# A change to a kernel

A Trainium2 kernel in Tile for eight cores. Each change is traced through the code before it is run; then its result is given, and at the end why.

## The inputs

From the reference program:

~~~python
D_MODEL = 1024
BATCH = 1
SEQ = 1024
DEPTH = 1
D_MIX = D_MODEL
HEAD_DIM = 64
ATTN_WIDTH = D_MIX // 2
CONV_WIDTH = D_MIX - ATTN_WIDTH
N_HEADS = ATTN_WIDTH // HEAD_DIM
N_KV_HEADS = 2
GQA_GROUP = N_HEADS // N_KV_HEADS
KV_WIDTH = N_KV_HEADS * HEAD_DIM
N_CONV_GROUPS = CONV_WIDTH // HEAD_DIM
WINDOW = 128
CONV_K = 3
IN_WIDTH = ATTN_WIDTH + 2 * KV_WIDTH + 3 * CONV_WIDTH
N_KEYS = 128
N_EXPERTS = N_KEYS * N_KEYS
PEER_HEADS = 8
PEER_TOPK = 16
D_KEY = 256
D_HALF = D_KEY // 2
PEER_CHUNK = 128
EPS = 1e-6
NEG = -1e30
kernel_name = "hybrid_swa_sink_shortconv_peer_adaln"
_drawn_inputs = setup_float32
def setup_float32(seed: int = 0) -> dict:
    key = jax.random.key(0)
    ks = jax.random.split(key, 20)
    D = D_MODEL
    f32 = jnp.float32
    return {
        "x": jax.random.normal(ks[0], (BATCH, SEQ, D), f32),
        "c": jax.random.normal(ks[1], (BATCH, D), f32),
        "w_ada": jax.random.normal(ks[2], (D, 6 * D), f32) * D ** -0.5,
        "b_ada": jax.random.normal(ks[3], (6 * D,), f32) * 0.02,
        "norm1_g": 1.0 + 0.02 * jax.random.normal(ks[4], (D,), f32),
        "w_in": jax.random.normal(ks[5], (D, IN_WIDTH), f32) * D ** -0.5,
        "b_in": jax.random.normal(ks[6], (IN_WIDTH,), f32) * 0.02,
        "attn_sinks": jax.random.normal(ks[7], (N_HEADS,), f32) * 0.5,
        "conv_w": jax.random.normal(ks[8], (CONV_K, CONV_WIDTH), f32) * CONV_K ** -0.5,
        "attn_out_g": 1.0 + 0.02 * jax.random.normal(ks[9], (ATTN_WIDTH,), f32),
        "conv_out_g": 1.0 + 0.02 * jax.random.normal(ks[10], (CONV_WIDTH,), f32),
        "w_out": jax.random.normal(ks[11], (D_MIX, D), f32) * D_MIX ** -0.5,
        "b_out": jax.random.normal(ks[12], (D,), f32) * 0.02,
        "norm2_g": 1.0 + 0.02 * jax.random.normal(ks[13], (D,), f32),
        "w_query": jax.random.normal(ks[14], (D, PEER_HEADS * D_KEY), f32) * D ** -0.5,
        "peer_keys1": jax.random.normal(ks[15], (PEER_HEADS, N_KEYS, D_HALF), f32) * D_HALF ** -0.5,
        "peer_keys2": jax.random.normal(ks[16], (PEER_HEADS, N_KEYS, D_HALF), f32) * D_HALF ** -0.5,
        "peer_u": jax.random.normal(ks[17], (N_EXPERTS, D), f32) * D ** -0.5,
        "peer_v": jax.random.normal(ks[18], (N_EXPERTS, D), f32) * PEER_HEADS ** -0.5,
        "final_g": 1.0 + 0.02 * jax.random.normal(ks[19], (D,), f32),
    }
def setup_float32(seed=0):
    import zlib
    import numpy as np
    out = dict(_drawn_inputs(seed))
    spreads = {}
    factors = {'norm1_g': 2.99,
     'b_in': 2.671,
     'attn_sinks': 173.701,
     'attn_out_g': 14.636,
     'conv_out_g': 14.258,
     'b_out': 10.459,
     'norm2_g': 10.682,
     'final_g': 21.519}
    for name, (base, spread) in spreads.items():
        noise = np.random.default_rng([zlib.crc32(name.encode()), seed]).standard_normal(out[name].shape)
        drawn = base * np.exp(spread * noise) if base else spread * noise
        out[name] = __import__('jax').numpy.asarray(drawn.astype(out[name].dtype))
    for name, factor in factors.items():
        out[name] = (out[name] * factor).astype(out[name].dtype)
    return out
def setup_inputs():
    return {k: jnp.asarray(v).astype(jnp.bfloat16) for k, v in setup_float32(0).items()}
~~~

## The kernel

This version passes the check below. Parts that the changes do not touch are left out, as marked.

~~~python
from concourse import mybir
import concourse.bass as bass
BF = mybir.dt.bfloat16
F16 = mybir.dt.float16
F32 = mybir.dt.float32
I32 = mybir.dt.int32
ALU = mybir.AluOpType
ACT = mybir.ActivationFunctionType
AX = mybir.AxisListType
C8 = ("core_a", "core_b", "hbm")
RG = [list(range(8))]
BIG = 1e30
# ... lines 13 to 20 left out
class DmaPacer:
    def __init__(self, tc, depth):
        self.tc, self.depth, self.past = tc, depth, []
    def __call__(self, eng, out, in_):
        d = eng.dma_start(out=out, in_=in_)
        if len(self.past) >= self.depth:
            self.tc.add_manual_dep(
# ... lines 28 to 30 left out
                reason="pace",
            )
        self.past.append(d)
        return d
def kernel(tc, ins, outs):
    nc = tc.nc
    out = outs[0]
    x = ins["x"]
    v, s, g, pe = nc.vector, nc.scalar, nc.gpsimd, nc.tensor
    with (
        tc.sbuf_pool(name="const", bufs=1) as cp,
        tc.sbuf_pool(name="big", bufs=1) as bp_,
        tc.psum_pool(name="ps", bufs=4) as pp,
        tc.manual_schedule(engines={mybir.EngineType.PE, mybir.EngineType.Activation, mybir.EngineType.DVE, mybir.EngineType.Pool, mybir.EngineType.SP}),
    ):
        def pbig(shape, dt=F32):
            return pp.tile(shape, dt, name="pbig", tag="pbig", bufs=4)
        K = 1024
# ... lines 49 to 59 stand in the diff
            ib0=188 * K, ib1=188 * K + 256, cand=188 * K + 512, cand2=190 * K + 128, t16c=191 * K + 768,
            lists=192 * K + 256, pa0=193 * K, pa1=193 * K + 512, pb0=194 * K, pb1=194 * K + 256, gv=194 * K + 512, lT=195 * K,
            y=181 * K, fjunk=185 * K, yo=187 * K,
        )
        class BP:
            def tile(self, shape, dt, name, bufs=1):
                return bp_.tile(shape, dt, name=name, tag=name, bufs=bufs, offset=OFF[name])
        bp = BP()
        def psm(shape, dt=F32):
            return pp.tile(shape, dt, name="psm", tag="psm", bufs=4)
        def pbig(shape, dt=F32):
            return pp.tile(shape, dt, name="pbig", tag="pbig", bufs=4)
# ... lines 72 to 80 left out
        s.dma_start(out=rows0[0:8, :], in_=ins["c"][0, :].rearrange("(k p) -> k p", p=128))
        s.dma_start(out=rows0[8:14, :], in_=ins["b_ada"][:].rearrange("(k p) -> k p", p=128))
# ... lines 83 to 87 left out
        pace = DmaPacer(tc, 3)
        wada = bp.tile([128, 8, 768], BF, name="wada")
        w_ada_v = ins["w_ada"].rearrange("(k p) n -> p k n", p=128)
        for q in range(4):
            pace(nc.sync, wada[:, 2 * q : 2 * q + 2, :], w_ada_v[:, 2 * q : 2 * q + 2, :])
        flag = cp.tile([128, 1], F32, name="flag")
        nc.sync.dma_start(out=flag[:], in_=ftab[:, bass.ds(pid, 1)])
        rows = cp.tile([62, 128], BF, name="rows")
        def vrow(r0, n, src):
# ... lines 97 to 105 stand in the diff
        vrow(34, 4, ins["attn_out_g"][:].rearrange("(k p) -> k p", p=128))
        vrow(38, 4, ins["conv_out_g"][:].rearrange("(k p) -> k p", p=128))
        vrow(42, 8, ins["b_out"][:].rearrange("(k p) -> k p", p=128))
        bv = cp.tile([1, 128], BF, name="bv")
        g.dma_start(out=bv[:], in_=b_in[640:768].rearrange("(o n) -> o n", o=1))
        sinks = cp.tile([128, 8], BF, name="sinks")
        g.dma_start(out=sinks[:], in_=ins["attn_sinks"][:].partition_broadcast(128))
        win = bp.tile([128, 8, 2304], BF, name="win")
# ... lines 114 to 147 stand in the diff
        for t_ in (idb, idh, idf):
            v.tensor_scalar(out=t_[:], in0=jmp[:], scalar1=0.0, scalar2=None, op0=ALU.is_equal)
        onesb = cp.tile([128, 128], BF, name="onesb")
        v.memset(onesb[:], 1.0)
        halfs = cp.tile([128, 128], BF, name="halfs")
        v.memset(halfs[:], 0.0)
        v.memset(halfs[0:64, 0:64], 1.0)
        v.memset(halfs[64:128, 64:128], 1.0)
        mask = cp.tile([128, 256], BF, name="mask")
        v.tensor_scalar(out=mask[:, 128:256], in0=jmp[:], scalar1=0.0, scalar2=BIG, op0=ALU.is_gt, op1=ALU.mult)
        v.tensor_scalar(out=mask[:, 0:128], in0=jmp[:], scalar1=0.0, scalar2=BIG, op0=ALU.is_le, op1=ALU.mult)
        def rsqrt(out, in_, n, r=slice(0, 128)):
            s.activation(out=out, in_=in_, func=ACT.Ln, scale=1.0 / n, bias=epst[r, 0:1])
            s.activation(out=out, in_=out, func=ACT.Exp, scale=-0.5)
        vp0 = psm([128, 14], BF)
        pe.transpose(vp0[:], rows0[:], idb[0:14, 0:14])
        vc0 = cp.tile([128, 14], F32, name="vc0")
        v.tensor_copy(out=vc0[:], in_=vp0[:])
        cc = vc0[:, 0:8]
        t1 = cp.tile([128, 8], F32, name="t1")
# ... lines 168 to 177 stand in the diff
        for i, xt in enumerate((xo, xp)):
            junk = bp.tile([128, 1024], BF, name="junk")
            s.activation(out=junk[:], in_=xt[:], func=ACT.Square, accum_out=ss[:, i : i + 1])
        rsqrt(rs[:], ss[:], 1024)
        for i, xt in enumerate((xo, xp)):
            xn = bp.tile([128, 1024], F16, name="xn", bufs=2)
            v.tensor_scalar(out=xn[:], in0=xt[:], scalar1=rs[:, i : i + 1], scalar2=None, op0=ALU.mult)
            xns.append(xn)
        hps = [pbig([128, 4, 256], F16) for _ in range(2)]
# ... lines 187 to 205 stand in the diff
            iotab = cp.tile([128, 128], BF, name="iotab")
            g.iota(iotab[:], pattern=[[1, 128]], base=0, channel_multiplier=0, allow_small_or_imprecise_dtypes=True)
            iotai = cp.tile([128, 4, 128], I32, name="iotai")
# ... lines 209 to 216 left out
            vps = psm([128, 62], BF)
            pe.transpose(vps[:], rows[:], idb[0:62, 0:62])
            vc = cp.tile([128, 62], F32, name="vc")
            v.tensor_copy(out=vc[:], in_=vps[:])
            fbig = cp.tile([128, 1], F32, name="fbig")
            v.tensor_scalar(out=fbig[:], in0=flag[:], scalar1=BIG, scalar2=None, op0=ALU.mult)
            fnot = cp.tile([128, 1], F32, name="fnot")
            v.tensor_scalar(out=fnot[:], in0=flag[:], scalar1=-1.0, scalar2=1.0, op0=ALU.mult, op1=ALU.add)
            v.tensor_scalar(out=mask[:, 0:128], in0=mask[:, 0:128], scalar1=fbig[:, 0:1], scalar2=None, op0=ALU.max)
            nsink = cp.tile([128, 8], F32, name="nsink")
            v.tensor_scalar(out=nsink[:], in0=sinks[:], scalar1=-1.0, scalar2=None, op0=ALU.mult)
            cc_.wait_inc(cc_.sems[0], inc, acquire=[ada[:]])
        adf = ada[:].rearrange("p a b -> p (a b)")
        gs1 = cp.tile([128, 8], F32, name="gs1")
        v.scalar_tensor_tensor(out=gs1[:], in0=adf[:, 8:16], scalar=1.0, in1=vc[:, 0:8], op0=ALU.add, op1=ALU.mult)
# ... lines 232 to 238 stand in the diff
        gb = cp.tile([128, 8], F32, name="gb")
        v.tensor_tensor(out=gb[:], in0=adf[:, 16:24], in1=vc[:, 42:50], op=ALU.mult)
        xT = bp.tile([128, 8, 128], F32, name="xT")
        for k in range(8):
            s.activation(out=xT[:, k, :], in_=xTps[:, k, :], func=ACT.Identity, bias=gb[:, k : k + 1])
# ... lines 244 to 266 stand in the diff
            vo = kvps[:, 256 + 128 * t : 384 + 128 * t]
            for k in range(8):
                pe.matmul(vo, lhsT=hT[:, k, 128 * t : 128 * t + 128], rhs=win[:, k, 640:768], start=(k == 0), stop=False)
            pe.matmul(vo, lhsT=onesb[0:1, :], rhs=bv[0:1, :], start=False, stop=True)
        vv = bp.tile([128, 2, 128], F16, name="vv")
        s.copy(out=vv[:], in_=kvps[:, 256:512].rearrange("p (t n) -> p t n", t=2))
        banks = []
        for c2 in range(2):
            for b in range(2):
                sp = pbig([128, 2, 256])
# ... lines 277 to 296 stand in the diff
        def conv_mm(c):
            cu = psm([128, 512])
            for i in range(2):
                w0 = 1280 + 512 * i + 128 * c
                for k in range(8):
                    pe.matmul(cu[:, 130 * i : 130 * i + 130], lhsT=win[:, k, w0 : w0 + 128], rhs=hT[:, k, 126:256], start=(k == 0), stop=(k == 7))
            for k in range(8):
                w0 = 768 + 128 * c
                pe.matmul(cu[:, 260:388], lhsT=win[:, k, w0 : w0 + 128], rhs=hT[:, k, 128:256], start=(k == 0), stop=(k == 7))
            return cu
        def conv_z(c, cu):
            cg = bp.tile([128, 130], F32, name="cg", bufs=2)
            s.activation(out=cg[:], in_=cu[:, 0:130], func=ACT.Identity, bias=vc[:, 26 + c : 27 + c])
            v.scalar_tensor_tensor(out=z[:, c, :], in0=cu[:, 130:260], scalar=vc[:, 30 + c : 31 + c], in1=cg[:], op0=ALU.add, op1=ALU.mult)
            v.tensor_scalar(out=z[:, c, 0:2], in0=z[:, c, 0:2], scalar1=fnot[:, 0:1], scalar2=None, op0=ALU.mult)
        def conv_taps(c, cu):
            for t in range(3):
                pe.matmul(cu[:, 0:128], lhsT=dgw[:, 4 * t + c, :], rhs=z[:, c, t : t + 128], start=(t == 0), stop=(t == 2))
        def conv_y(c, cu):
            bg = bp.tile([128, 130], F32, name="cg", bufs=2)
            s.activation(out=bg[:, 0:128], in_=cu[:, 260:388], func=ACT.Identity, bias=vc[:, 22 + c : 23 + c])
            v.tensor_tensor(out=yc[:, c, :], in0=cu[:, 0:128], in1=bg[:, 0:128], op=ALU.mult)
        def p_transpose(i):
            h0 = banks[i][0]
# ... lines 321 to 391 stand in the diff
        x1q = bp.tile([128, 8, 128], BF, name="x1q")
        for pb_ in range(4):
            mps = pbig([128, 2, 128])
            for dd in range(2):
                d = 2 * pb_ + dd
                for k in range(8):
                    pe.matmul(mps[:, dd, :], lhsT=wout[:, k, 128 * d : 128 * d + 128], rhs=mixT[:, k, :], start=(k == 0), stop=(k == 7))
            for dd in range(2):
# ... lines 400 to 408 stand in the diff
        for d in range(8):
            xr = bp.tile([128, 128], F32, name="xr", bufs=4)
            v.scalar_tensor_tensor(out=xr[:], in0=x1T[:, d, :], scalar=gs2[:, d : d + 1], in1=rsB[:], op0=ALU.mult, op1=ALU.mult)
            s.activation(out=h2T[:, d, :], in_=xr[:], func=ACT.Identity, bias=adf[:, 24 + d : 25 + d])
        vt = bp.tile([128, 16, 1024], BF, name="vt")
        pv_v = ins["peer_v"].rearrange("(k p) n -> p k n", p=128)
        for q in range(8):
            pace(nc.sync, vt[:, 2 * q : 2 * q + 2, :], pv_v[:, 2 * q : 2 * q + 2, :])
        hall = bp.tile([128, 8, 8, 128], F16, name="hall")
        hall_cc = tc.collective(replica_groups=RG, shared_outs=[hall[:]], sems=1)
        cc_ = hall_cc.__enter__()
# ... lines 420 to 458 stand in the diff
            for hh in range(4):
                w0 = (4 * hq + hh) * 256 + 128 * i
                for k in range(8):
                    pe.matmul(qp[:, hh, :], lhsT=wq[:, k, w0 : w0 + 128], rhs=h2T[:, k, :], start=(k == 0), stop=(k == 7))
            qr = bp.tile([128, 4, 128], F16, name="qr", bufs=2)
            s.copy(out=qr[:], in_=qp[:])
            return qr
        def score_group(hq, i, qr):
            sp = psm([128, 4, 128])
            for hh in range(4):
                pe.matmul(sp[:, hh, :], lhsT=qr[:, hh, :], rhs=keyT[:, i, 4 * hq + hh, :], start=True, stop=True)
            pk = bp.tile([128, 4, 128], F32, name="pk", bufs=2)
            v.scalar_tensor_tensor(
                out=pk[:].bitcast(I32), in0=sp[:].bitcast(I32), scalar=-128, in1=iotai[:],
                op0=ALU.bitwise_and, op1=ALU.bitwise_or,
            )
            pk2 = bp.tile([128, 4, 128], F32, name="pk2", bufs=2)
            hd = range(4)
            tt = [t16[i][:, 4 * hq + hh, :] for hh in hd]
            for hh in hd:
                v.max(out=tt[hh][:, 0:8], in_=pk[:, hh, :])
            for hh in hd:
# ... lines 481 to 494 stand in the diff
            v.tensor_scalar(out=vl[:].bitcast(I32), in0=t16[i][:].bitcast(I32), scalar1=-128, scalar2=None, op0=ALU.bitwise_and)
            ii = bp.tile([128, 8, 16], I32, name="ii%d" % i)
# ... lines 497 to 499 left out
            vals.append(vl)
            idx.append(ib)
        cand = bp.tile([128, 8, 50], F32, name="cand")
        o = 0
        for a in range(8):
            n = nb[a]
            v.tensor_tensor(
                out=cand[:, :, o : o + n], in0=vals[0][:, :, a : a + 1].to_broadcast([128, 8, n]),
                in1=vals[1][:, :, 0:n], op=ALU.add,
            )
            o += n
        v.tensor_tensor(
            out=cand[:, :, 42:50], in0=vals[0][:, :, 8:16], in1=vals[1][:, :, 0:1].to_broadcast([128, 8, 8]), op=ALU.add,
# ... lines 513 to 523 left out
        for i in range(2):
# ... lines 525 to 537 left out
            v.tensor_tensor(
                out=ohv, in0=ohv, in1=idx[i][:].unsqueeze(2).to_broadcast([128, 8, 16, 16]), op=ALU.mult,
# ... lines 540 to 560 stand in the diff
        v.tensor_copy(out=gm[:], in_=gv[:, :, 0:1])
        v.tensor_tensor(out=gv[:], in0=gv[:], in1=gm[:].to_broadcast([128, 8, 16]), op=ALU.subtract)
        s.activation(out=gv[:], in_=gv[:], func=ACT.Exp)
        gsum = cp.tile([128, 8], F32, name="gsum")
        v.tensor_reduce(out=gsum[:], in_=gv[:], axis=AX.X, op=ALU.add)
        v.reciprocal(out=gsum[:], in_=gsum[:])
        v.tensor_tensor(
# ... lines 568 to 573 stand in the diff
        lT = bp.tile([128, 3, 128], BF, name="lT")
        v.tensor_copy(out=lT[:], in_=lps[:])
        iota16 = bp.tile([128, 128, 16], BF, name="iota16")
        v.tensor_copy(out=iota16[:], in_=iotab[:].unsqueeze(2).to_broadcast([128, 128, 16]))
        wrecv = bp.tile([128, 8, 8, 16, 16], BF, name="wrecv")
        def one_hots(p):
            a1 = bp.tile([128, 128, 16], BF, name="a1", bufs=2)
            a2 = bp.tile([128, 128, 16], BF, name="a2", bufs=2)
            sel = [lT[:, i, 16 * p : 16 * p + 16].unsqueeze(1).to_broadcast([128, 128, 16]) for i in range(3)]
            v.tensor_tensor(out=a1[:], in0=sel[0], in1=iota16[:], op=ALU.is_equal)
            v.tensor_tensor(out=a2[:], in0=sel[1], in1=iota16[:], op=ALU.is_equal)
            v.tensor_tensor(out=a1[:], in0=sel[2], in1=a1[:], op=ALU.mult)
            return a1, a2
        ohs = []
        wincs = []
        with tc.collective(replica_groups=RG, shared_outs=[wrecv[:, p] for p in range(8)], sems=8) as cc_:
            def w_piece(p):
                a1, a2 = ohs[p]
                ws = bp.tile([128, 128, 16], BF, name="wsend", bufs=3)
                for t4 in range(4):
                    wp = psm([128, 4, 128])
                    for t in range(4):
                        tt = 4 * t4 + t
                        pe.matmul(wp[:, t, :], lhsT=a2[:, :, tt], rhs=a1[:, :, tt], start=True, stop=True)
                    s.copy(out=ws[:, :, 4 * t4 : 4 * t4 + 4], in_=wp[:].rearrange("p t i -> p i t"))
                wincs.append(cc_.remote_dma_broadcast_einops(
                    wrecv[:, p], ws[:], remote_sem=cc_.sems[p], rearrange="R p (S a) t -> S p R a t"))
            ohs.append(one_hots(0))
# ... lines 602 to 610 stand in the diff
        y = bp.tile([128, 1024], F32, name="y")
        fjunk = bp.tile([128, 1024], BF, name="fjunk")
# ... lines 613 to 615 left out
        ya = bp.tile([128, 8, 1024], BF, name="ya")
        x1f = x1[:].rearrange("p a b -> p (a b)")
# ... lines 618 to 624 stand in the diff
            )
            return gt
        rincs = {}
        sums = {}
        with tc.collective(
            replica_groups=RG, shared_outs=[recv[:, p] for p in range(8)] + [ya[32 * q : 32 * q + 32] for q in range(4)], sems=13,
        ) as cc_:
            def send(p, key, cs):
                rincs[key] = cc_.remote_dma_broadcast_einops(
                    recv[:, p, cs], prs[p][:, cs], remote_sem=cc_.sems[key], rearrange="R (S a) n -> S (R a) n")
            def mm2(p, gt):
                pr_ = bp.tile([128, 1024], BF, name="prin", bufs=3)
                prs[p] = pr_
                for hf in range(2):
                    op_ = pbig([128, 512])
                    for e in range(16):
                        pe.matmul(
                            op_[:], lhsT=gt[:, e].rearrange("p r t -> p (r t)"), rhs=vt[:, e, 512 * hf : 512 * hf + 512],
                            start=(e == 0), stop=(e == 15),
                        )
                    cs = slice(512 * hf, 512 * hf + 512)
# ... lines 646 to 650 left out
            def add_up(p):
                q = p // 2
                r = slice(32 * q, 32 * q + 32)
                if p % 2 == 0:
                    sums[q] = [psm([128, 512]) for _ in range(2)]
                if p < 7:
                    cc_.wait_inc(cc_.sems[p], rincs[p], acquire=[recv[:, p]])
                for hf in range(2):
                    cs = slice(512 * hf, 512 * hf + 512)
                    if p == 7:
                        cc_.wait_inc(cc_.sems[7 + hf], rincs[7 + hf], acquire=[recv[:, 7, cs]])
                    pe.matmul(sums[q][hf][r, :], lhsT=fold[:, p % 2, :], rhs=recv[:, p, cs], start=(p % 2 == 0), stop=(p % 2 == 1))
            def final(q):
                r = slice(32 * q, 32 * q + 32)
                for hf in range(2):
                    cs = slice(512 * hf, 512 * hf + 512)
                    v.tensor_tensor(out=y[r, cs], in0=sums[q][hf][r, :], in1=x1f[r, cs], op=ALU.add)
                    s.activation(out=fjunk[r, cs], in_=y[r, cs], func=ACT.Square, accum_out=fs[r, hf : hf + 1])
                v.tensor_tensor(out=fs[r, 0:1], in0=fs[r, 0:1], in1=fs[r, 1:2], op=ALU.add)
                rsqrt(fr[r], fs[r, 0:1], 1024, r)
                v.scalar_tensor_tensor(out=yo[r], in0=y[r], scalar=fr[r, 0:1], in1=fg[r], op0=ALU.mult, op1=ALU.mult)
                inc = cc_.remote_dma_broadcast_einops(ya[r], yo[r], remote_sem=cc_.sems[9 + q], repeat="R p n -> S p R n")
# ... lines 673 to 681 stand in the diff
                    if p % 2 == 0:
                        final(p // 2 - 1)
            add_up(7)
            final(3)
~~~

## The check

Each version is built for the chip and then run in the instruction-level simulator with its race detector on. The run must end, and the outputs must be finite and agree with the reference within bounds. A version can fail by a data race, a semaphore race, a deadlock, NaN or inf, wrong values, a read of memory that it has not written, or a refusal by the build. The simulator fills memory that was never written with NaN and refuses most reads of bytes that still belong to an earlier tile. Tile gives a tile its slot at its first write; tiles of one tag take their slots in the order in which the code first writes them, while other ready work may be reordered; a deadlock over slots is found when the kernel is built. The race detector takes semaphore waits and drains, with what follows from them, as order. Queue order serves between TensorE's matmuls and transposes, except in the row-tile case below; on another engine it does not order a compute instruction's write after an earlier compute instruction's read, whatever the distance. It also counts as data races, when nothing orders them, two engines on one PSUM bank and 32-partition quadrant, reads included; two matmuls from different row tiles of one tiling mode into one bank and quadrant; and two Pool instructions in which different Q7 cores both read or both write the same 16 partitions, the cores being counted from each operand's start partition. A wait on an engine's compute instruction covers its earlier compute instructions. Most reads of SBUF or PSUM bytes last written under another tensor's name are refused, padding included.

## Change 1, to the kernel above

~~~diff
--- before.py
+++ after.py
@@ -49,11 +49,11 @@
         OFF = dict(
             win=0, xo=36 * K, xp=38 * K, xn=40 * K, hT=44 * K, dgw=40 * K, hall=0, wrecv=16 * K, ya=0,
             wada=48 * K, wout=60 * K, cg=76 * K, z=77 * K + 128, ysq=79 * K + 256, junk=76 * K, vt=48 * K,
-            wq=81 * K, gt=81 * K, prin=89 * K, recv=95 * K, iota16=89 * K, a1=93 * K, a2=101 * K,
+            wq=81 * K, gt=81 * K, prin=149 * K, recv=95 * K, iota16=89 * K, a1=93 * K, a2=101 * K,
             ug=113 * K,
-            unat=149 * K, wsend=149 * K,
+            unat=149 * K, unatb=48 * K, keysn=161 * K, wsend=149 * K,
             x1T=161 * K, h2T=165 * K, keyT=167 * K, fg=171 * K,
-            xT=173 * K, x1=173 * K, dg=177 * K, pr=177 * K, pT=181 * K, qT=185 * K, kT=186 * K, kT2=196 * K, vv=186 * K + 512, mixT=187 * K,
+            xT=173 * K, x1=173 * K, dg=177 * K, pr=177 * K, pT=181 * K, qT=185 * K, kT=186 * K, vv=186 * K + 512, mixT=187 * K,
             osq=189 * K, on=191 * K, yc=192 * K, yr=194 * K, x1q=177 * K, xr=179 * K,
             qr=36 * K, pk=38 * K, pk2=42 * K, oh0=181 * K, oh1=177 * K,
             t16_0=185 * K, t16_1=185 * K + 512, vl0=186 * K, vl1=186 * K + 512, ii0=187 * K, ii1=187 * K + 512,
@@ -97,9 +97,9 @@
             g.dma_start(out=rows[r0 : r0 + n, :], in_=src)
         b_in = ins["b_in"]
         vrow(0, 8, ins["norm1_g"][:].rearrange("(k p) -> k p", p=128))
-        vrow(16, 5, b_in[0:640].rearrange("(k p) -> k p", p=128))
-        for b in range(2):
-            g.dma_start(out=rows[21:22, 64 * b : 64 * b + 64], in_=b_in[576 - 64 * b : 640 - 64 * b].rearrange("(o n) -> o n", o=1))
+        g.dma_start(
+            out=rows[16:20, :].rearrange("c (g e) -> c g e", g=2), in_=b_in[0:512].rearrange("(g c e) -> c g e", g=2, c=4))
+        vrow(20, 2, b_in[512:768].rearrange("(k p) -> k p", p=128))
         vrow(22, 12, b_in[768:2304].rearrange("(k p) -> k p", p=128))
         vrow(50, 12, ins["conv_w"].rearrange("t (k p) -> (t k) p", p=128))
         vrow(8, 8, ins["norm2_g"][:].rearrange("(k p) -> k p", p=128))
@@ -114,34 +114,16 @@
         w_in_v = ins["w_in"].rearrange("(k p) n -> p k n", p=128)
         for q in range(4):
             pace(nc.sync, win[:, 2 * q : 2 * q + 2, 0:768], w_in_v[:, 2 * q : 2 * q + 2, 0:768])
-        for k in range(8):
-            pace(nc.sync, win[:, k, 768:2304], w_in_v[:, k, 768:2304])
+        for h in range(2):
+            for kh in range(2):
+                ks = slice(4 * kh, 4 * kh + 4)
+                for gi in range(3):
+                    cs = slice(768 + 512 * gi + 256 * h, 1024 + 512 * gi + 256 * h)
+                    pace(nc.sync, win[:, ks, cs], w_in_v[:, ks, cs])
         wout = bp.tile([128, 8, 1024], BF, name="wout")
         w_out_v = ins["w_out"].rearrange("(k p) n -> p k n", p=128)
         for q in range(4):
             pace(nc.sync, wout[:, 2 * q : 2 * q + 2, :], w_out_v[:, 2 * q : 2 * q + 2, :])
-        keys = []
-        kn = bp.tile([128, 2, 8, 128], BF, name="unat", bufs=3)
-        for nm in ("peer_keys1", "peer_keys2"):
-            kt = kn[:, len(keys)]
-            pace(nc.sync, kt, ins[nm].rearrange("h n d -> n h d"))
-            keys.append(kt)
-        u_v = ins["peer_u"].rearrange("(k p) n -> p k n", p=128)
-        unat = []
-        def load_u(q):
-            ut = bp.tile([128, 2, 1024], BF, name="unat", bufs=3)
-            pace(nc.sync, ut[:], u_v[:, 2 * q : 2 * q + 2, :])
-            unat.append(ut)
-        for q in range(2):
-            load_u(q)
-        wq = bp.tile([128, 8, 2048], BF, name="wq")
-        w_q_v = ins["w_query"].rearrange("(k p) n -> p k n", p=128)
-        for q in range(8):
-            pace(nc.sync, wq[:, :, 256 * q : 256 * q + 256], w_q_v[:, :, 256 * q : 256 * q + 256])
-        for q in range(2, 8):
-            load_u(q)
-        fg = bp.tile([128, 1024], BF, name="fg")
-        pace(nc.sync, fg[:], ins["final_g"][:].partition_broadcast(128))
         idb = cp.tile([128, 128], BF, name="idb")
         idh = cp.tile([128, 128], F16, name="idh")
         idf = cp.tile([128, 128], F32, name="idf")
@@ -168,10 +150,8 @@
         s.activation(out=t1[:], in_=cc, func=ACT.Exp, scale=-1.0)
         v.tensor_scalar(out=t1[:], in0=t1[:], scalar1=1.0, scalar2=None, op0=ALU.add)
         v.reciprocal(out=t1[:], in_=t1[:])
-        v.tensor_tensor(out=t1[:], in0=t1[:], in1=cc, op=ALU.mult)
-        sil = cp.tile([128, 8, 2], BF, name="sil")
-        v.tensor_copy(out=sil[:, :, 0], in_=t1[:])
-        v.tensor_tensor(out=sil[:, :, 1], in0=t1[:], in1=sil[:, :, 0], op=ALU.subtract)
+        sil = cp.tile([128, 8], F16, name="sil")
+        v.tensor_tensor(out=sil[:], in0=t1[:], in1=cc, op=ALU.mult)
         ss = cp.tile([128, 2], F32, name="ss")
         rs = cp.tile([128, 2], F32, name="rs")
         xns = []
@@ -187,19 +167,21 @@
         for i, xn in enumerate(xns):
             for k in range(8):
                 pe.transpose(hps[k // 4][:, k % 4, 128 * (1 - i) : 256 - 128 * i], xn[:, 128 * k : 128 * k + 128], idh[:])
-        xTps = psm([128, 8, 128], BF)
+        xTps = pbig([128, 8, 128], BF)
         for k in range(8):
             pe.transpose(xTps[:, k, :], xo[:, 128 * k : 128 * k + 128], idb[:])
-        aps = psm([128, 6, 2])
+        aps = psm([128, 6])
         for j in range(6):
             for k in range(8):
                 pe.matmul(
-                    aps[:, j, :], lhsT=wada[:, k, 128 * j : 128 * j + 128], rhs=sil[:, k, :],
+                    aps[:, j : j + 1], lhsT=wada[:, k, 128 * j : 128 * j + 128], rhs=sil[:, k : k + 1],
                     start=(k == 0), stop=(k == 7),
                 )
+        warm = pbig([128, 512])
+        for _ in range(8):
+            pe.matmul(warm[:], lhsT=idh[:], rhs=xns[0][:, 0:512], start=True, stop=True)
         amine = cp.tile([128, 6], F32, name="amine")
-        v.tensor_tensor(out=amine[:], in0=aps[:, :, 0], in1=vc0[:, 8:14], op=ALU.add)
-        v.tensor_tensor(out=amine[:], in0=aps[:, :, 1], in1=amine[:], op=ALU.add)
+        v.tensor_tensor(out=amine[:], in0=aps[:], in1=vc0[:, 8:14], op=ALU.add)
         ada = cp.tile([128, 8, 6], F32, name="ada")
         with tc.collective(replica_groups=RG, shared_outs=[ada[:]], sems=1) as cc_:
             inc = cc_.remote_dma_broadcast_einops(ada[:], amine[:], remote_sem=cc_.sems[0], repeat="R p k -> S p R k")
@@ -232,7 +214,7 @@
         hT = bp.tile([128, 8, 256], F16, name="hT")
         for k in range(8):
             src = hps[k // 4][:, k % 4, :]
-            if k in (1, 4, 6):
+            if k >= 4:
                 s.activation(out=hT[:, k, :], in_=src, func=ACT.Identity, scale=gs1[:, k : k + 1], bias=adf[:, k : k + 1])
             else:
                 v.tensor_scalar(out=hT[:, k, :], in0=src, scalar1=gs1[:, k : k + 1], scalar2=adf[:, k : k + 1], op0=ALU.mult, op1=ALU.add)
@@ -244,23 +226,38 @@
         dgw = bp.tile([128, 12, 128], F16, name="dgw")
         for i in range(12):
             v.tensor_scalar(out=dgw[:, i, :], in0=idh[:], scalar1=vc[:, 50 + i : 51 + i], scalar2=None, op0=ALU.mult)
+        keysn = bp.tile([128, 2, 8, 128], BF, name="keysn")
+        for i, nm in enumerate(("peer_keys1", "peer_keys2")):
+            pace(nc.sync, keysn[:, i], ins[nm].rearrange("h n d -> n h d"))
+        keys = [keysn[:, 0], keysn[:, 1]]
+        nwq = [0]
+        u_v = ins["peer_u"].rearrange("(k p) n -> p k n", p=128)
+        unat = []
+        wq = bp.tile([128, 8, 2048], BF, name="wq")
+        w_q_v = ins["w_query"].rearrange("(k p) n -> p k n", p=128)
+        def load_u(q):
+            ut = bp.tile([128, 2, 1024], BF, name="unatb" if 3 <= q < 6 else "unat", bufs=3)
+            pace(nc.sync, ut[:], u_v[:, 2 * q : 2 * q + 2, :])
+            unat.append(ut)
+        def load_wq(q):
+            pace(nc.sync, wq[:, :, 256 * q : 256 * q + 256], w_q_v[:, :, 256 * q : 256 * q + 256])
+        for kind in "uuwwwwuuwwwwuuuu":
+            (load_u if kind == "u" else load_wq)(len(unat) if kind == "u" else nwq[0])
+            nwq[0] += kind == "w"
+        fg = bp.tile([128, 1024], BF, name="fg")
+        pace(nc.sync, fg[:], ins["final_g"][:].partition_broadcast(128))
         kvps = psm([128, 512])
         for k in range(8):
             pe.matmul(kvps[:, 0:256], lhsT=win[:, k, 512:640], rhs=hT[:, k, :], start=(k == 0), stop=(k == 7))
-        kps2 = psm([128, 256])
-        for b in range(2):
-            for k in range(8):
-                pe.matmul(kps2[64 * b : 64 * b + 64, :], lhsT=win[:, k, 576 - 64 * b : 640 - 64 * b], rhs=hT[:, k, :], start=(k == 0), stop=(k == 7))
         kT = bp.tile([128, 256], F16, name="kT")
         s.activation(out=kT[:], in_=kvps[:, 0:256], func=ACT.Identity, bias=vc[:, 20:21])
-        kT2 = bp.tile([128, 256], F16, name="kT2")
-        s.activation(out=kT2[:], in_=kps2[:], func=ACT.Identity, bias=vc[:, 21:22])
         qps = psm([128, 4, 128])
         qT = bp.tile([128, 4, 128], F16, name="qT")
         for c in range(4):
             for k in range(8):
-                w = win[:, k, 128 * c : 128 * c + 128]
-                pe.matmul(qps[:, c, :], lhsT=w, rhs=hT[:, k, 128:256], start=(k == 0), stop=(k == 7))
+                for b in range(2):
+                    w = win[:, k, 256 * b + 64 * c : 256 * b + 64 * c + 64]
+                    pe.matmul(qps[64 * b : 64 * b + 64, c, :], lhsT=w, rhs=hT[:, k, 128:256], start=(k == 0), stop=(k == 7))
         for c in range(4):
             v.tensor_scalar(out=qT[:, c, :], in0=qps[:, c, :], scalar1=vc[:, 16 + c : 17 + c], scalar2=-0.125, op0=ALU.add, op1=ALU.mult)
         for t in range(2):
@@ -277,20 +274,20 @@
                 hd = slice(64 * b, 64 * b + 64)
                 for cc2 in range(2):
                     c = 2 * c2 + cc2
-                    pe.matmul(sp[:, cc2, :], lhsT=qT[hd, c, :], rhs=(kT if b == c2 else kT2)[hd, :], start=True, stop=False)
+                    pe.matmul(sp[:, cc2, :], lhsT=qT[hd, c, :], rhs=kT[hd, :], start=True, stop=False)
                     pe.matmul(sp[:, cc2, :], lhsT=idb[:], rhs=mask[:], start=False, stop=True)
-                banks.append((4 * c2 + b, sp))
+                banks.append((4 * b + 2 * c2, sp))
         den = cp.tile([128, 8], F32, name="den")
         sk = cp.tile([128, 8], F32, name="sk")
         pr = bp.tile([128, 8, 256], BF, name="pr")
         pT = bp.tile([128, 8, 2, 128], BF, name="pT")
         negm = cp.tile([128, 8], F32, name="negm")
         for i, (h0, sp) in enumerate(banks):
-            hs = slice(h0, h0 + 3, 2)
+            hs = slice(h0, h0 + 2)
             v.tensor_reduce(out=negm[:, hs], in_=sp[:], axis=AX.X, op=ALU.min)
             v.tensor_tensor(out=negm[:, hs], in0=negm[:, hs], in1=nsink[:, hs], op=ALU.min)
             for j in range(2):
-                h = h0 + 2 * j
+                h = h0 + j
                 s.activation(out=pr[:, h, :], in_=sp[:, j, :], func=ACT.Exp, scale=-1.0, bias=negm[:, h : h + 1], accum_out=den[:, h : h + 1])
         yc = bp.tile([128, 4, 128], F32, name="yc")
         z = bp.tile([128, 4, 130], F16, name="z")
@@ -321,71 +318,87 @@
             tp = pbig([128, 2, 2, 128], BF)
             for j in range(2):
                 for jj in range(2):
-                    pe.transpose(tp[:, j, jj, :], pr[:, h0 + 2 * j, 128 * jj : 128 * jj + 128], idb[:])
-            v.tensor_copy(out=pT[:, h0 : h0 + 3 : 2], in_=tp[:])
+                    pe.transpose(tp[:, j, jj, :], pr[:, h0 + j, 128 * jj : 128 * jj + 128], idb[:])
+            v.tensor_copy(out=pT[:, h0 : h0 + 2], in_=tp[:])
+        def pair_norm(pr2):
+            c0 = 2 * pr2
+            ysq = bp.tile([128, 2, 128], BF, name="ysq", bufs=2)
+            s.activation(out=ysq[:], in_=yc[:, c0 : c0 + 2, :], func=ACT.Square)
+            yss = psm([128, 256])
+            pe.matmul(yss[:], lhsT=halfs[:], rhs=ysq[:].rearrange("p a b -> p (a b)"), start=True, stop=True)
+            return yss
+        def pair_out(pr2, yss):
+            c0 = 2 * pr2
+            yrv = yr[:, c0 : c0 + 2, :].rearrange("p a b -> p (a b)")
+            rsqrt(yrv, yss[:], 64)
+            for c in (c0, c0 + 1):
+                v.scalar_tensor_tensor(out=mixT[:, 4 + c, :], in0=yc[:, c, :], scalar=vc[:, 38 + c : 39 + c], in1=yr[:, c, :], op0=ALU.mult, op1=ALU.mult)
+        yr = bp.tile([128, 4, 128], F32, name="yr")
         cus = {}
+        cus[0] = conv_mm(0)
         p_transpose(0)
         p_transpose(1)
-        cus[0] = conv_mm(0)
         conv_z(0, cus[0])
+        cus[1] = conv_mm(1)
         p_transpose(2)
         p_transpose(3)
         ops_ = psm([128, 8, 64])
         for h0, _ in banks:
             for j in range(2):
-                h = h0 + 2 * j
+                h = h0 + j
                 for jj in range(2):
                     pe.matmul(ops_[:, h, :], lhsT=pT[:, h, jj, :], rhs=vv[:, jj, 64 * (h // 4) : 64 * (h // 4) + 64], start=(jj == 0), stop=(jj == 1))
+        conv_z(1, cus[1])
+        conv_taps(0, cus[0])
         v.tensor_tensor(out=sk[:], in0=sinks[:], in1=negm[:], op=ALU.add)
         s.activation(out=sk[:], in_=sk[:], func=ACT.Exp)
         osq = bp.tile([128, 8, 64], F32, name="osq")
         s.activation(out=osq[:], in_=ops_[:], func=ACT.Square)
-        conv_taps(0, cus[0])
-        cus[1] = conv_mm(1)
+        cus[2] = conv_mm(2)
+        conv_taps(1, cus[1])
         v.tensor_tensor(out=den[:], in0=den[:], in1=sk[:], op=ALU.add)
+        conv_y(0, cus[0])
         rden = cp.tile([128, 8], F32, name="rden")
         v.reciprocal(out=rden[:], in_=den[:])
-        conv_y(0, cus[0])
         oss = cp.tile([128, 8], F32, name="oss")
         v.tensor_reduce(out=oss[:], in_=osq[:], axis=AX.X, op=ALU.add)
-        conv_z(1, cus[1])
         v.tensor_tensor(out=oss[:], in0=oss[:], in1=rden[:], op=ALU.mult)
+        conv_y(1, cus[1])
         v.tensor_tensor(out=oss[:], in0=oss[:], in1=rden[:], op=ALU.mult)
+        conv_z(2, cus[2])
         fac = cp.tile([128, 8], F32, name="fac")
         rsqrt(fac[:], oss[:], 64)
-        cus[2] = conv_mm(2)
-        conv_taps(1, cus[1])
+        cus[3] = conv_mm(3)
+        conv_taps(2, cus[2])
         v.tensor_tensor(out=fac[:], in0=fac[:], in1=rden[:], op=ALU.mult)
         on = bp.tile([128, 512], F16, name="on")
         v.tensor_tensor(
             out=on[:].rearrange("p (h e) -> p h e", h=8), in0=ops_[:],
             in1=fac[:].unsqueeze(2).to_broadcast([128, 8, 64]), op=ALU.mult,
         )
-        conv_y(1, cus[1])
-        conv_z(2, cus[2])
-        cus[3] = conv_mm(3)
+        mixT = bp.tile([128, 8, 128], F16, name="mixT")
+        conv_z(3, cus[3])
+        conv_y(2, cus[2])
+        conv_taps(3, cus[3])
+        yss0 = pair_norm(0)
         onT = psm([128, 4, 128], F16)
         for c in range(4):
             pe.transpose(onT[:, c, :], on[:, 128 * c : 128 * c + 128], idh[:])
-        conv_taps(2, cus[2])
-        conv_z(3, cus[3])
-        mixT = bp.tile([128, 8, 128], F16, name="mixT")
+        conv_y(3, cus[3])
+        yss1 = pair_norm(1)
         for c in range(4):
-            if c % 2:
-                s.mul(mixT[:, c, :], onT[:, c, :], vc[:, 34 + c : 35 + c])
-            else:
-                v.tensor_scalar(out=mixT[:, c, :], in0=onT[:, c, :], scalar1=vc[:, 34 + c : 35 + c], scalar2=None, op0=ALU.mult)
-        conv_y(2, cus[2])
-        conv_taps(3, cus[3])
-        conv_y(3, cus[3])
-        ysq = bp.tile([128, 4, 128], BF, name="ysq")
-        s.activation(out=ysq[:], in_=yc[:], func=ACT.Square)
-        yss = psm([128, 512])
-        pe.matmul(yss[:], lhsT=halfs[:], rhs=ysq[:].rearrange("p a b -> p (a b)"), start=True, stop=True)
-        yr = bp.tile([128, 4, 128], F32, name="yr")
-        rsqrt(yr[:].rearrange("p a b -> p (a b)"), yss[:], 64)
-        for c in range(4):
-            v.scalar_tensor_tensor(out=mixT[:, 4 + c, :], in0=yc[:, c, :], scalar=vc[:, 38 + c : 39 + c], in1=yr[:, c, :], op0=ALU.mult, op1=ALU.mult)
+            v.tensor_scalar(out=mixT[:, c, :], in0=onT[:, c, :], scalar1=vc[:, 34 + c : 35 + c], scalar2=None, op0=ALU.mult)
+        pair_out(0, yss0)
+        pair_out(1, yss1)
+        ug = bp.tile([128, 18, 1024], BF, name="ug")
+        uT = [ug[:, e + 2, :].rearrange("p (k f) -> p k f", k=8) for e in range(16)]
+        def u_transpose(e):
+            tp = psm([128, 8, 128], BF)
+            for k in range(8):
+                pe.transpose(tp[:, k, :], unat[e // 2][:, e % 2, 128 * k : 128 * k + 128], idb[:])
+            s.copy(out=uT[e], in_=tp[:])
+        for e in range(2):
+            u_transpose(e)
         gs2 = cp.tile([128, 8], F32, name="gs2")
         v.scalar_tensor_tensor(out=gs2[:], in0=adf[:, 32:40], scalar=1.0, in1=vc[:, 8:16], op0=ALU.add, op1=ALU.mult)
         x1T = bp.tile([128, 8, 128], F32, name="x1T")
@@ -400,9 +413,20 @@
                 d = 2 * pb_ + dd
                 v.scalar_tensor_tensor(out=x1T[:, d, :], in0=mps[:, dd, :], scalar=adf[:, 16 + d : 17 + d], in1=xT[:, d, :], op0=ALU.mult, op1=ALU.add)
             s.activation(out=x1q[:, 2 * pb_ : 2 * pb_ + 2, :], in_=x1T[:, 2 * pb_ : 2 * pb_ + 2, :], func=ACT.Square)
+        keyT = bp.tile([128, 2, 8, 128], BF, name="keyT")
+        kps = []
+        def key_transpose(i):
+            tp = pbig([128, 8, 128], BF)
+            for h in range(8):
+                pe.transpose(tp[:, h, :], keys[i][:, h, :], idb[:])
+            kps.append(tp)
+        key_transpose(0)
         ssp = psm([128, 128])
         for d in range(8):
             pe.matmul(ssp[:], lhsT=onesb[:], rhs=x1q[:, d, :], start=(d == 0), stop=(d == 7))
+        key_transpose(1)
+        for i in range(2):
+            v.tensor_copy(out=keyT[:, i], in_=kps[i][:])
         rsB = cp.tile([128, 128], F32, name="rsB")
         rsqrt(rsB[:], ssp[:], 1024)
         h2T = bp.tile([128, 8, 128], F16, name="h2T")
@@ -420,39 +444,12 @@
         hall_inc = cc_.remote_dma_broadcast_einops(hall[:], h2T[:], remote_sem=cc_.sems[0], repeat="R p k t -> S p R k t")
         cc_.wait_inc(cc_.sems[0], hall_inc, acquire=[hall[:]])
         hall_cc.__exit__(None, None, None)
-        dg = bp.tile([128, 8, 128], F16, name="dg")
-        for d in range(8):
-            v.tensor_scalar(out=dg[:, d, :], in0=idh[:], scalar1=adf[:, 40 + d : 41 + d], scalar2=None, op0=ALU.mult)
-        g2 = cp.tile([128, 1024], F16, name="g2")
-        for hf in range(2):
-            tp = pbig([128, 512])
-            pe.matmul(tp[:], lhsT=onesb[:], rhs=dg[:, 4 * hf : 4 * hf + 4, :].rearrange("p a b -> p (a b)"), start=True, stop=True)
-            s.copy(out=g2[:, 512 * hf : 512 * hf + 512], in_=tp[:])
-        fold = cp.tile([128, 2, 32], BF, name="fold")
-        v.memset(fold[:], 0.0)
-        with nc.allow_low_precision(reason="one nonzero term"):
-            for i in range(2):
-                v.tensor_reduce(
-                    out=fold[:, i, 16 * i : 16 * i + 16], in_=idf[:].rearrange("p (r t) -> p t r", r=8), axis=AX.X, op=ALU.add)
         x1 = bp.tile([128, 8, 128], F32, name="x1")
-        keyT = bp.tile([128, 2, 8, 128], BF, name="keyT")
         for hf in range(2):
             tp = pbig([128, 4, 128])
             for dd in range(4):
                 pe.transpose(tp[:, dd, :], x1T[:, 4 * hf + dd, :], idf[:])
             s.copy(out=x1[:, 4 * hf : 4 * hf + 4, :], in_=tp[:])
-        for i in range(2):
-            tp = pbig([128, 8, 128], BF)
-            for h in range(8):
-                pe.transpose(tp[:, h, :], keys[i][:, h, :], idb[:])
-            s.copy(out=keyT[:, i], in_=tp[:])
-        ug = bp.tile([128, 18, 1024], BF, name="ug")
-        uT = [ug[:, e + 2, :].rearrange("p (k f) -> p k f", k=8) for e in range(16)]
-        def u_transpose(e):
-            tp = pbig([128, 8, 128], BF)
-            for k in range(8):
-                pe.transpose(tp[:, k, :], unat[e // 2][:, e % 2, 128 * k : 128 * k + 128], idb[:])
-            s.copy(out=uT[e], in_=tp[:])
         t16 = [bp.tile([128, 8, 16], F32, name="t16_%d" % i) for i in range(2)]
         def q_group(hq, i):
             qp = psm([128, 4, 128])
@@ -481,14 +478,43 @@
                 v.match_replace(out=pk2[:, hh, :], in_to_replace=tt[hh][:, 0:8], in_values=pk[:, hh, :], imm_value=-3e38)
             for hh in hd:
                 v.max(out=tt[hh][:, 8:16], in_=pk2[:, hh, :])
-        groups = [(0, 0), (0, 1), (1, 0), (1, 1)]
-        qrs = []
-        for n, (hq, i) in enumerate(groups):
-            qrs.append(q_group(hq, i))
-            u_transpose(n)
-            if n:
-                score_group(*groups[n - 1], qrs[n - 1])
-        score_group(*groups[3], qrs[3])
+        gel = ug[:, 0:16, :]
+        def a_block(e):
+            for hf in range(2):
+                ap_ = pbig([128, 512])
+                for k in range(8):
+                    pe.matmul(
+                        ap_[:], lhsT=uT[e][:, k, :], rhs=hall[:, 4 * hf : 4 * hf + 4, k, :],
+                        start=(k == 0), stop=(k == 7),
+                    )
+                s.activation(out=gel[:, e, 512 * hf : 512 * hf + 512], in_=ap_[:], func=ACT.Gelu)
+        qr0 = q_group(0, 0)
+        u_transpose(2)
+        qr1 = q_group(0, 1)
+        score_group(0, 0, qr0)
+        u_transpose(3)
+        score_group(0, 1, qr1)
+        dg = bp.tile([128, 8, 128], F16, name="dg")
+        for d in range(8):
+            v.tensor_scalar(out=dg[:, d, :], in0=idh[:], scalar1=adf[:, 40 + d : 41 + d], scalar2=None, op0=ALU.mult)
+        g2 = cp.tile([128, 1024], F16, name="g2")
+        for hf in range(2):
+            tp = pbig([128, 512])
+            pe.matmul(tp[:], lhsT=onesb[:], rhs=dg[:, 4 * hf : 4 * hf + 4, :].rearrange("p a b -> p (a b)"), start=True, stop=True)
+            s.copy(out=g2[:, 512 * hf : 512 * hf + 512], in_=tp[:])
+        fold = cp.tile([128, 2, 32], BF, name="fold")
+        v.memset(fold[:], 0.0)
+        with nc.allow_low_precision(reason="one nonzero term"):
+            for i in range(2):
+                v.tensor_reduce(
+                    out=fold[:, i, 16 * i : 16 * i + 16], in_=idf[:].rearrange("p (r t) -> p t r", r=8), axis=AX.X, op=ALU.add)
+        a_block(0)
+        qr0 = q_group(1, 0)
+        u_transpose(4)
+        qr1 = q_group(1, 1)
+        score_group(1, 0, qr0)
+        u_transpose(5)
+        score_group(1, 1, qr1)
         vals, idx = [], []
         for i in range(2):
             vl = bp.tile([128, 8, 16], F32, name="vl%d" % i)
@@ -540,21 +566,11 @@
             )
             with nc.allow_low_precision(reason="one nonzero term"):
                 v.tensor_reduce(out=lists[:, i, :], in_=oh[:], axis=AX.X, op=ALU.add)
-        gel = ug[:, 0:16, :]
-        def a_block(e):
-            for hf in range(2):
-                ap_ = pbig([128, 512])
-                for k in range(8):
-                    pe.matmul(
-                        ap_[:], lhsT=uT[e][:, k, :], rhs=hall[:, 4 * hf : 4 * hf + 4, k, :],
-                        start=(k == 0), stop=(k == 7),
-                    )
-                s.activation(out=gel[:, e, 512 * hf : 512 * hf + 512], in_=ap_[:], func=ACT.Gelu)
-        FIRST = 9
-        for e in range(FIRST):
+        FIRST = 8
+        for e in range(1, 6):
             a_block(e)
-            for n in range(4 + 2 * e, min(6 + 2 * e, 16)):
-                u_transpose(n)
+            u_transpose(4 + 2 * e)
+            u_transpose(5 + 2 * e)
         gv = bp.tile([128, 8, 16], F32, name="gv")
         v.tensor_scalar(out=gv[:].bitcast(I32), in0=t16c[:].bitcast(I32), scalar1=-256, scalar2=None, op0=ALU.bitwise_and)
         gm = cp.tile([128, 8, 1], F32, name="gm")
@@ -568,6 +584,8 @@
             out=lists[:, 2, :].rearrange("p (h k) -> p h k", h=8), in0=gv[:],
             in1=gsum[:].unsqueeze(2).to_broadcast([128, 8, 16]), op=ALU.mult,
         )
+        for e in range(6, FIRST):
+            a_block(e)
         lps = psm([128, 3, 128], BF)
         for i in range(3):
             pe.transpose(lps[:, i, :], lists[:, i, :], idb[:])
@@ -602,9 +620,9 @@
             for e in range(FIRST, 16):
                 a_block(e)
                 p = e - FIRST
-                ohs.append(one_hots(p + 1))
+                if p < 7:
+                    ohs.append(one_hots(p + 1))
                 w_piece(p)
-            w_piece(7)
             for p in range(8):
                 cc_.wait_inc(cc_.sems[p], wincs[p], acquire=[wrecv[:, p]])
         recv = bp.tile([128, 8, 1024], BF, name="recv")
@@ -618,7 +636,7 @@
         s.preload_act_table_set("natural_log_exp_and_others")
         out_v = out[0].rearrange("(r p) n -> p r n", p=128)
         def gate_mul(p):
-            gt = bp.tile([128, 16, 8, 16], BF, name="gt", bufs=2)
+            gt = bp.tile([128, 16, 8, 16], BF, name="gt", bufs=3)
             v.tensor_tensor(
                 out=gt[:], in0=gel.rearrange("p e (r t) -> p e r t", r=8)[:, :, :, 16 * p : 16 * p + 16],
                 in1=wrecv[:, p].rearrange("p r a t -> p a r t"), op=ALU.mult,
@@ -673,9 +691,10 @@
                 cc_.wait_inc(cc_.sems[9 + q], inc, acquire=[ya[r]])
                 nc.sync.dma_start(out=out_v[r], in_=ya[r])
             prs = {}
-            gts = [gate_mul(0)]
+            gts = [gate_mul(0), gate_mul(1)]
             for p in range(8):
-                gts.append(gate_mul(p + 1) if p < 7 else None)
+                if p < 6:
+                    gts.append(gate_mul(p + 2))
                 mm2(p, gts[p])
                 if p:
                     add_up(p - 1)
~~~

### Trace

1. Inventory, in diff order.
- OFF: `prin` 89K→149K; `unatb=48*K` and `keysn=161*K` new; `kT2` dropped; `x1T=161 * K` unchanged context.
- `rows` 16..21 filled from `b_in`, 16..19 in a head-permuted order.
- `win` loads recut; key, `peer_u`, `wq` and `fg` loads moved later on `nc.sync`.
- `sil` becomes one F16 column set; `aps` becomes [128, 6]; `xTps` moves to `pbig`; `warm` is new in `pbig`.
- The `hT` engine split changes.
- `keysn` tile, `load_u` with two tags, and an interleaved load order.
- K and Q projections: `kps2` gone, `qps` written in two 64-partition halves; scores and `banks` reindexed.
- Conv and attention order redone; `pair_norm`/`pair_out` with `ysq` bufs 2.
- `u_transpose` moves to `psm`, two run early; `key_transpose` placed around `ssp`; `keyT` copies move to DVE.
- `dg`, `g2`, `fold`, `a_block` and score groups reordered; `FIRST` 9→8; the `w_piece` loop loses its tail call.
- `gt` bufs 3, two gates ahead.

2. Bias rows. `b_in[0:512].rearrange("(g c e) -> c g e", g=2, c=4)` puts `b_in[256g+64c+e]` in row 16+c, column 64g+e. `qps[64*b.., c]` uses `win` columns `256*b + 64*c`, which is head 4b+c. Bias and weight agree at c=0, b=1 (columns 256..319, bias 256..319) and at c=3, b=1 (448..511). Rows 20 and 21 come from `b_in[512:768]`; row 20 is the K bias that `vc[:, 20:21]` reads. All 62 rows stay written: 0-7, 8-15, 16-19, 20-21, 22-33, 34-41, 42-49, 50-61.

3. Do the interleaved groups in `qps` clear one another's bits? For b=0 the output is on quadrants 0-1, for b=1 on 2-3. The Trainium skill's PSUM page makes a `first_mm` clear cover one bank times the quadrants written, so b=1's start leaves b=0's bits alone. Column c=1 starts after c=0 has accumulated all eight k in both halves. Contraction is over 128 rows throughout, so no row tile changes. Sound.

4. Scores: `kT[hd, :]` with hd = 64b holds KV head b, and heads 4b+c need KV head b. `banks.append((4 * b + 2 * c2, sp))` with `h = h0 + j` gives head 4b+2c2+j, matching c = 2c2+cc2. `vv` uses `64 * (h // 4)`, the same KV head. `pT[:, h0 : h0 + 2]` is contiguous. Values hold.

5. `sil` F16 [128, 8] as rhs gives one output column per j; `aps` is [128, 6] and is added to `vc0[:, 8:14]`. Shapes match. `pbig` at that point: two `hps`, `xTps`, `warm`: four slots. `warm` has only writers on TensorE and so can be released.

6. `psm` in the conv part: `cus[0]`, `cus[1]`, `ops_`, `cus[2]` make four; `cus[3]` can take `cus[0]`'s slot because `conv_y(0)` precedes it. `yss0` takes `cus[1]`'s after `conv_y(1)`, `onT` takes that of `ops_` after `on`, and `yss1` takes `cus[2]`'s after `conv_y(2)`. No cycle here.

7. `unatb` is 3 × 4 KiB at 48K..60K, where `wada` (8×768×2 = 12 KiB) ended its use at `aps`. `vt` starts at 48K and holds 32 KiB, so its first DMA waits for the transposes of e=6..11. These run in the loop `for e in range(1, 6)`, at e=1 (6, 7), e=2 (8, 9) and e=3 (10, 11). None of them needs `vt`, whose first reader is `mm2`. The `u` loads q=6, 7 reuse `unat` slots after transposes 0..3, and nothing in front of those transposes needs q=6. That chain can move.

8. `keysn`: what else lies on its bytes? `keysn` is [128, 2, 8, 128] BF = 2·8·128·2 = 4096 bytes per partition, 161K..165K. `x1T` is [128, 8, 128] F32 = 8·128·4 = 4096 bytes, also 161K..165K. The overlap is total. In the earlier code the keys lived in a `unat` slot (149K..161K), clear of `x1T`.

9. Are the lifetimes disjoint? The first write of `keysn` is the pair of DMAs `pace(nc.sync, keysn[:, i], ...)`, traced just after `dgw`. The first write of `x1T` is the `v.scalar_tensor_tensor(out=x1T[:, d, :], in0=mps[:, dd, :], ...)` loop. The readers of `keysn` are `pe.transpose(tp[:, h, :], keys[i][:, h, :], idb[:])` in `key_transpose(0)` and `key_transpose(1)`, both written after that loop. `x1T` is read later still, by `xr` and by the transposes into `x1`. So the lifetimes cross. `x1T` can have its bytes only once `keysn` is released, and that release depends on both key transposes.

10. Can the key transposes run before `x1T` is written? PE is in the `manual_schedule` set. On PE the code order is mps 0..3, `key_transpose(0)`, eight `ssp` matmuls, `key_transpose(1)`.
- `ssp` reads `x1q[:, d, :]`, written by the Square of `x1T[:, 2 * pb_ : 2 * pb_ + 2, :]`.
- `x1T` waits for the release of `keysn`, which waits for `key_transpose(1)`.
- `key_transpose(1)` stands behind `ssp` on PE, which waits for `x1q`. The cycle is closed.
There is a second, tighter cycle: the four `mps` tiles fill all four `pbig` slots, and `key_transpose(0)` needs a fifth, so `mps` 0 must be released by its DVE reader, which is the very instruction that writes `x1T`.

11. Could the outcome instead be a read of foreign bytes? That would need `x1T` to be placed over `keysn` while it still has readers to come. A slot is given at first write, and the release of a tile depends on all its accessors, so the placement waits and the wait cannot be met. A lesser possibility remains that `keysn` reads bytes of `x1T`.

12. Remaining places, briefly. `gt` 3 × 4 KiB at 81K..93K ends below `recv` at 95K; its third slot covers `iota16`, done by then. `prin` at 149K..155K follows `wsend`. `w_piece(p)` runs for p=0..7 as e goes 8..15, and `ohs` gains p+1 for p<7, giving eight entries, so every `sems[p]` has its increment. `gts` holds 0..7: two at first, then p+2 for p<6. `u_transpose` covers 0..5 and then 6..15. `a_block(0)` reads `uT[0]` and writes `gel` row 0, two rows below `ug` row 2. These stand.

13. Weighing: the arithmetic and indices hold up, while the bytes 161K..165K are claimed by `x1T` before the last readers of `keysn`, and those readers stand behind work that needs `x1T`. The cycle does not depend on timing. The forecast is a deadlock over slots found at the build; the next likeliest is a read of another tile's data.

Verdict before the run: it deadlocks (chance of passing: 7 in 100).

### Result

The version deadlocked.

~~~text
concourse.bass_interp.DeadlockException: Deadlock detected!
Tile x1T_777 (needed by I-796, InstTensorScalarPtr from kernel.py::414) is waiting for a slot of tag 'x1T' (without tag= or offset=, a tile's tag is its name) of pool 'big' (bufs=1); live tiles on the bytes of that tag's free slots: keysn_355.
Tile pbig_860 (needed by I-861, InstMatmult from kernel.py::421) is waiting for a slot of tag 'pbig' (without tag= or offset=, a tile's tag is its name) of pool 'ps' (bufs=4); all of that tag's slots are held by pbig_779, pbig_799, pbig_819, pbig_839.
Tile unat_381 (needed by I-382, InstDMACopy from kernel.py::25) is waiting for a slot of tag 'unat' (without tag= or offset=, a tile's tag is its name) of pool 'big' (bufs=3); all of that tag's slots are held by unat_361, unat_367, unat_379.
If the tiles on a line above must be live at the same time, raise bufs= for their tag or give some of them another tag.
If tiles on the same bytes must be live at the same time, give one of them other bytes, for example with offset= or a larger ring window.
Core 0, ins I-384, InstDMACopy from kernel.py::25 deadlocked waiting for instruction I-382, InstDMACopy from kernel.py::25 to start in instruction I-384
Core 0, ins I-797, InstTensorScalarPtr from kernel.py::414 deadlocked waiting for instruction I-796, InstTensorScalarPtr from kernel.py::414 to start in instruction I-797
Core 0, ins I-798, InstActivation from kernel.py::415 deadlocked waiting for instruction I-796, InstTensorScalarPtr from kernel.py::414 to complete in instruction I-798
Core 0, ins I-798, InstActivation from kernel.py::415 deadlocked waiting for instruction I-797, InstTensorScalarPtr from kernel.py::414 to complete in instruction I-798
Core 0, ins I-816, InstTensorScalarPtr from kernel.py::414 deadlocked waiting for instruction I-797, InstTensorScalarPtr from kernel.py::414 to start in instruction I-816
[cut]
~~~

## Trying a fix

Steps 8 to 10 found this: `x1T_777` waits for `keysn_355`, and `pbig_860` is the fifth `pbig` tile; `unat_381` waits behind the same stall. `x1T` needs 4 KiB disjoint from `keysn`. At 16K only `win`, finished, and the later `wrecv` overlap it.

~~~diff
--- before.py
+++ after.py
@@ -53,5 +53,5 @@
             ug=113 * K,
             unat=149 * K, unatb=48 * K, keysn=161 * K, wsend=149 * K,
-            x1T=161 * K, h2T=165 * K, keyT=167 * K, fg=171 * K,
+            x1T=16 * K, h2T=165 * K, keyT=167 * K, fg=171 * K,
             xT=173 * K, x1=173 * K, dg=177 * K, pr=177 * K, pT=181 * K, qT=185 * K, kT=186 * K, vv=186 * K + 512, mixT=187 * K,
             osq=189 * K, on=191 * K, yc=192 * K, yr=194 * K, x1q=177 * K, xr=179 * K,
~~~

`x1T` at 16K..20K starts after `conv_mm(3)`, the last reader of `win`, clears `hall` at 0..16K, and ends before `wrecv`. The DVE reads of `mps` then free `pbig` slots for both key transposes, and the later `u_transpose` calls free `unat`. The risk is a fault beyond the stall: `vt` waits on SP for `unatb`, whose transposes follow blocks that need `hall`, so the sends of `hall` must not queue behind it. Chance of passing: 82 in 100.

The patched version passed the check.

The run confirms that moving `x1T` clears the stall and that the sends of `hall` do not block behind `vt`; the patched version was not run on a chip. The patch cures the fault and gives up no part of the change: `mixT` already places the `x1T` writes after `win`'s readers. The cause's "the fifth `pbig` tile" holds only counted from the first `mps` tile; the kernel has earlier `pbig` tiles.

## Why change 1 failed

The rule that decides the case is Tile's slot rule: a tile takes its bytes at its first write, and of overlapping tiles placed by offset each waits there for the last use of those written earlier, in program order. Since PE and DVE are in `manual_schedule`, neither can run a later instruction first to free them. Before the change the keys lay in a `unat` slot at 149K, clear of `x1T`, so its writes could go ahead and free the `mps` slots.

On a chip this order never arises, because the build stops.

On a chip. The build stops while the instructions are being ordered, so no program exists and nothing reaches a chip.

The trace in hindsight. The forecast of a deadlock was right, and steps 8 to 10 decided it. The message shows the cycle that step 10 calls "second, tighter"; the first one, through `ssp` and `key_transpose(1)`, is also closed by the code, but the printed part of the message does not list it.

The result settles step 11's doubt, "A lesser possibility remains that `keysn` reads bytes of `x1T`": the build waited and stopped. Step 9's "`x1T` is read later still" leaves out the Square into `x1q`, which reads it before the key transposes; step 10 counts that read. Step 7's `unat` chain is no cycle of its own: its q=7 load stalled because `u_transpose(2)` and `(3)` stand behind the key transposes, and in the patched version it went through with no edit there.

To carry over. When a change gives a tile a new fixed offset, list every tile on those bytes and check that no reader of an earlier tile needs the next tile's first write, be it through its data, through the slots it takes, or through what stands in front of it in its engine's fixed order. Count the pool slots that those readers need as well.
